# A change to a kernel

A Trainium2 kernel in raw Bass. Each change is traced through the code before it is run; then its result is given, and at the end why.

## The inputs

From the reference program:

~~~python
D_MODEL = 1024
BATCH = 1
SEQ = 256
DEPTH = 2
HEAD_DIM = 64
A_HEADS = 6
A_KV_HEADS = 2
A_GROUP = A_HEADS // A_KV_HEADS
A_WIDTH = A_HEADS * HEAD_DIM
CMP_BLOCK = 32
CMP_STRIDE = 16
SEL_BLOCK = 64
N_SELECT = 16
WINDOW = 512
NSA_Q_BLOCK = 64
FORCE = 1e4
B_HEADS = 4
B_WIDTH = B_HEADS * HEAD_DIM
CONV_K = 4
MLSTM_CHUNK = 64
C_HEADS = 6
C_NOPE = 64
C_ROPE = 32
C_V = 64
C_WIDTH = C_HEADS * C_V
Q_RANK = 192
KV_RANK = 128
ROPE_THETA = 10000.0
ATTN_Q_BLOCK = 128
D_MIX = A_WIDTH + B_WIDTH + C_WIDTH
REL_BUCKETS = 32
REL_MAX_DIST = 128
N_GROUPS = 4
EXPERTS_PER_GROUP = 8
N_EXPERTS = N_GROUPS * EXPERTS_PER_GROUP
TOP_K_INNER = 2
D_EXPERT = 256
EPS = 1e-6
NEG = -1e30
IN_SPLITS = (A_WIDTH, 3 * 2 * A_KV_HEADS * HEAD_DIM, 3 * A_HEADS,
             2 * B_WIDTH, B_WIDTH, 2 * B_HEADS, B_WIDTH,
             Q_RANK, KV_RANK, C_ROPE)
D_IN = 384 + 768 + 18 + 512 + 256 + 8 + 256 + 192 + 128 + 32
kernel_name = 'hybrid_nsa_mlstm_mla_hmoe'
~~~

The reference program's inputs, by name, type and shape:

~~~text
x: float32 [1, 256, 1024]
positions: int32 [1, 256]
rel_bias: float32 [32, 6]
norm1_g: float32 [2, 1024]
w_in: float32 [2, 1024, 2554]
nsa_cmp_pe: float32 [2, 2, 32, 64]
nsa_cmp_w1: float32 [2, 2, 32, 64, 64]
nsa_cmp_w2: float32 [2, 2, 64, 64]
nsa_q_norm: float32 [2, 64]
nsa_k_norm: float32 [2, 64]
nsa_out_norm: float32 [2, 384]
mlstm_conv: float32 [2, 4, 512]
mlstm_i_bias: float32 [2, 4]
mlstm_f_bias: float32 [2, 4]
mlstm_out_norm: float32 [2, 256]
mla_q_a_norm: float32 [2, 192]
mla_w_uq: float32 [2, 192, 576]
mla_kv_a_norm: float32 [2, 128]
mla_w_ukv: float32 [2, 128, 768]
mla_qk_norm: float32 [2, 2, 96]
mla_out_norm: float32 [2, 384]
w_out: float32 [2, 1024, 1024]
norm2_g: float32 [2, 1024]
moe_w_group: float32 [2, 1024, 4]
moe_b_group: float32 [2, 4]
moe_w_expert: float32 [2, 1024, 32]
moe_b_expert: float32 [2, 32]
moe_w_gate: float32 [2, 32, 1024, 256]
moe_w_up: float32 [2, 32, 1024, 256]
moe_w_down: float32 [2, 32, 256, 1024]
~~~

## The kernel

This version passes the check below. Parts that the changes do not touch are left out, as marked.

~~~python
from contextlib import ExitStack
import concourse.bass as bass
from concourse import mybir
ALU = mybir.AluOpType
ACT = mybir.ActivationFunctionType
AX = mybir.AxisListType
F32 = mybir.dt.float32
I32 = mybir.dt.int32
U32 = mybir.dt.uint32
P = 128
D = 1024
KM = D // P
SEQ = 256
CH = SEQ // P
DEPTH = 2
HD = 64
AH, AKV = 6, 2
AG = AH // AKV
AW = AH * HD
BH = 4
BW = BH * HD
CHD = 6
NOPE, ROPE = 64, 32
QK = NOPE + ROPE
QR, KVR = 192, 128
QRC = QR // 2
CMP_L, CMP_S = 32, 16
NCMP = (SEQ - CMP_L) // CMP_S + 1
CONV_K = 4
NG, EPG = 4, 8
NE = NG * EPG
FE = 256
NSLOT = 2 * SEQ
WIN = 64
NEX = NE - 1
NJOB = 8
EPS = 1e-6
NEG = -1e30
LOWEST = -3.0e38
BIASW = 384
C_KV, C_GATE, C_BQK, C_BV = AW, 1152, 1170, 1682
O_BV = C_BV - 512
O_IF, O_O, O_DQ = O_BV + BW, O_BV + BW + 8, O_BV + 2 * BW + 8
O_DKV, O_KR, PROJ = O_DQ + QR, O_DQ + QR + KVR, O_DQ + QR + KVR + ROPE
W_IN_ITEMS = [(1682, 2194), (2194, 2554), (0, 512), (512, 1170), (1170, 1682)]
SLOT = KM * 768
NSLOTS = 3
E0 = len(W_IN_ITEMS) + 2
ITEM_DMAS = [1, 1, 3, 1, 1, 1, 1] + [2] * NEX
JOB_SLOT = (E0 + NEX) % NSLOTS
JOB = NEX % 3
# ... lines 52 to 59 left out
N_GROUPS_ATT = 9
FILLERS = [[["kcT"], [], ["clog"]],
# ... lines 62 to 68 left out
def group_uses():
    uses = []
    for s in range(N_GROUPS_ATT + 2):
        if s == 6:
            uses += [(f, 7) for f in FILLERS[s][0]]
        if s < N_GROUPS_ATT:
            uses += [(f"LA{s}", 2 * (s % 2)), (f"LB{s}", 2 * (s % 2) + 1)]
        if s != 6:
            uses += [(f, 7) for f in FILLERS[s][0]]
        if 1 <= s <= N_GROUPS_ATT:
            uses += [(f"PA{s - 1}", 4), (f"PB{s - 1}", 5)]
        uses += [(f, 7) for f in FILLERS[s][1]]
        if s >= 2:
            uses += [(f"O{s - 2}", 6)]
        uses += [(f, 7) for f in FILLERS[s][2]]
    return uses
BANK_USES = [(f"xT{i}", i) for i in range(4)]
for _i, _n in enumerate(
        ["T3c0", "T3c1", "T4c0", "T4c1", "T0c0", "dqT", "dkvT", "ifT", "params", "T0c1", "uq00", "uq01", "uq10", "uq11",
         "ukv00", "ukv01", "ukv10", "ukv11", "umT", "mB0", "mB1", "T1ac0", "T1ac1", "T1b", "cmp0", "cmp1", "F01", "hid",
         "qT0", "qT1", "qT2", "kT0", "kT1", "F23", "comp"]):
    BANK_USES.append((_n, (4 + _i) % 8))
BANK_USES += group_uses()
BANK_USES += [(f"yT{i}", i) for i in range(4)] + [("wo00", 4), ("wo10", 5), ("wo01", 6), ("wo11", 7)]
BANK_USES += [(f"nT{i}", i) for i in range(4)] + [("rout", 4), ("rank", 5)]
BANK_USES += [(f"xs{m}", (6 + m) % 8) for m in range(8)] + [("cw0", 6), ("cw1", 7)]
BANK_USES += [(f"ys{i}", i) for i in range(8)] + [("fo00", 0), ("fo01", 1), ("fo10", 2), ("fo11", 3)]
PER_BANK = [sum(b == k for _, b in BANK_USES) for k in range(8)]
USE = {}
# ... lines 98 to 100 left out
def landed_at(item):
    s = item % NSLOTS
    return s, 16 * sum(ITEM_DMAS[j] for j in range(s, item + 1, NSLOTS))
DOWN_PER_LAYER = [16 * len(range((s - E0) % NSLOTS, NEX, NSLOTS)) for s in range(NSLOTS)]
LANDED_PER_LAYER = [16 * sum(ITEM_DMAS[s::NSLOTS]) for s in range(NSLOTS)]
def trunk(nc, t, out):
    x_in, positions, rel_bias = t["x"], t["positions"], t["rel_bias"]
    ctx = ExitStack()
    with ctx:
        def sb(name, shape, dt=F32):
            return ctx.enter_context(nc.sbuf_tensor(name, shape, dt))
        waits_passed = ctx.enter_context(nc.semaphore("waits_passed"))
        def settle(eng):
            eng.sem_inc(waits_passed, 1)
        class Signal:
            def __init__(self, name, per, credit=0):
                self.sem = ctx.enter_context(nc.semaphore(name))
                self.per, self.credit = per, credit
            def at(self, lay, k):
                return lay * self.per + (k + self.credit)
        x = sb("x", [P, CH, D])
        ring = sb("ring", [P, NSLOTS, SLOT])
        cst = sb("cst", [P, C128_W])
        ident = cst[:, 0:128]
        def const(name):
            a, w = C128_AT[name]
            return cst[:, a:a + w]
# ... lines 128 to 154 left out
        st = sb("st", [P, 256])
        ARENA = 23480
        arena = sb("arena", [P, ARENA + 1032])
        at = [0]
        def carve(*shape, parts=P, start=None):
            n = 1
            for s in shape:
                n *= s
            a = at[0] if start is None else start
            if start is None:
                at[0] = a + n
            v = arena[0:parts, a:a + n]
            if len(shape) == 1:
                return v
            names = "abcde"[:len(shape)]
            kw = {names[i]: shape[i] for i in range(len(shape))}
            return v.rearrange(f"p ({' '.join(names)}) -> p {' '.join(names)}", **kw)
        xn = carve(CH, KM, P)
        y = carve(CH, D, start=0)
        xT_at = at[0]
        xT = carve(KM, SEQ)
        moe_at = at[0]
        LP = [carve(768, start=xT_at), carve(768, start=xT_at + 768)]
        proj = carve(CH, PROJ)
# ... lines 179 to 190 left out
        qk = carve(4, SEQ)
# ... lines 192 to 194 left out
        ebuf = arena[:, ARENA:ARENA + 4 * SEQ].rearrange("p (k n) -> p k n", k=4)
# ... lines 196 to 203 left out
        PT = [carve(6, P, start=pt_at), carve(6, P, start=pt_at + 768)]
        eo = carve(CH, BW)
# ... lines 206 to 219 left out
        at[0] = moe_at
# ... lines 221 to 223 left out
        S = carve(CH, NSLOT)
# ... lines 225 to 253 left out
        bias_out = arena[0:AH, ARENA + 520:ARENA + 1032]
# ... lines 255 to 259 left out
        pos_i = sb("pos_i", [P, CH], I32)
        PS = ctx.enter_context(nc.psum_tensor("PS", [P, 8, 512], F32))
        bias_rows = nc.dram_tensor("bias_rows", [AH, P, 513], F32, kind="Internal").ap()
        filled = [Signal(f"bank{b}_filled", PER_BANK[b]) for b in range(8)]
        evacuated = [Signal(f"bank{b}_evacuated", PER_BANK[b], credit=1) for b in range(8)]
        landed = [ctx.enter_context(nc.semaphore(f"slot{s}_landed")) for s in range(NSLOTS)]
        down_landed = [ctx.enter_context(nc.semaphore(f"slot{s}_down_landed")) for s in range(NSLOTS)]
        n_att_dmas, n_moe_dmas = 19, 5
        att_params = ctx.enter_context(nc.semaphore("att_params"))
        moe_params = ctx.enter_context(nc.semaphore("moe_params"))
        x_loaded = ctx.enter_context(nc.semaphore("x_loaded"))
        table_dma = ctx.enter_context(nc.semaphore("table_dma"))
        setup_dma = ctx.enter_context(nc.semaphore("setup_dma"))
        bias_dma = ctx.enter_context(nc.semaphore("bias_dma"))
        setup_mem = ctx.enter_context(nc.semaphore("setup_mem"))
        pe_setup = ctx.enter_context(nc.semaphore("pe_setup"))
        vec_setup = ctx.enter_context(nc.semaphore("vec_setup"))
        angles_ready = ctx.enter_context(nc.semaphore("angles_ready"))
        act_setup = ctx.enter_context(nc.semaphore("act_setup"))
        vec_step = ctx.enter_context(nc.semaphore("vec_step"))
        act_step = ctx.enter_context(nc.semaphore("act_step"))
        pool_step = ctx.enter_context(nc.semaphore("pool_step"))
        out_dma = ctx.enter_context(nc.semaphore("out_dma"))
        x_new = Signal("x_new", 1, credit=1)
        sums1 = Signal("sums1", 1)
        sums2 = Signal("sums2", 1)
        sumsy = Signal("sumsy", 1)
        sumsc = Signal("sumsc", 1)
        head_sums = {n: Signal(f"{n}_sums", 1) for n in ("mla", "nsa_q", "nsa_k", "cmp_k", "mlstm")}
# ... lines 289 to 300 left out
        vblk_ready = Signal("vblk_ready", 1)
        clog_pre = Signal("clog_pre", 1)
        clog_exp = Signal("clog_exp", 1)
        conv_done = Signal("conv_done", 1)
        conv_exp = Signal("conv_exp", 1)
        qk_ready = Signal("qk_ready", 1)
        f_abs = Signal("f_abs", 1)
        f_log = Signal("f_log", 1)
# ... lines 309 to 315 left out
        eo_ready = Signal("eo_ready", 1)
# ... lines 317 to 319 left out
        p_exp = Signal("p_exp", N_GROUPS_ATT)
        y_scaled = Signal("y_scaled", 1)
        y_all = Signal("y_all", 1)
        x_mid = Signal("x_mid", 1)
        ge_pre = Signal("ge_pre", 1)
        ge_exp = Signal("ge_exp", 1)
        e2_pre = Signal("e2_pre", 1)
# ... lines 327 to 348 left out
        def is_filled(lay, use):
            b, k = USE[use]
            return filled[b].sem, filled[b].at(lay, k)
        def is_evacuated(lay, use):
            b, k = USE[use]
            return evacuated[b].sem, evacuated[b].at(lay, k)
        def is_free(lay, use):
            b, k = USE[use]
            return evacuated[b].sem, evacuated[b].at(lay, k - 1)
        def bank(use):
            return PS[:, USE[use][0], :]
        def has_landed(lay, item, extra=0):
            s, v = landed_at(item)
            return landed[s], lay * LANDED_PER_LAYER[s] + v + extra
        def job_counts(eng):
            return (eng.value_load(jobs_i[0:1, 2 * NJOB:2 * NJOB + 1], min_val=1, max_val=NJOB),
                    eng.value_load(jobs_i[0:1, 2 * NJOB + 1:2 * NJOB + 2], min_val=0, max_val=NJOB * DEPTH))
        def job_entry(eng, column, it, most):
            return eng.value_load(jobs_i[0:1, bass.ds(it + column * NJOB, 1)], min_val=0, max_val=most)
        def wait_job(eng, name, g, unit=1):
            eng.wait_ge(job[name].sem, g * unit + job[name].credit)
        def w_in_view(item):
            a, b = W_IN_ITEMS[item]
            return ring[:, item % NSLOTS, 0:KM * (b - a)].rearrange("p (m n) -> p m n", m=KM)
        w_cmp1 = ring[:, 2, KM * 512:KM * 512 + 2 * 16 * HD].rearrange("p (s j f) -> p s j f", s=2, j=16)
        def w_out_view(half):
            return ring[:, (5 + half) % NSLOTS, 0:KM * 512].rearrange("p (m n) -> p m n", m=KM)
        def w_gu(s):
            return ring[:, s, 0:KM * 2 * FE].rearrange("p (g m f) -> p g m f", g=2, m=KM)
        def w_dn(s):
            return ring[:, s, KM * 2 * FE:SLOT].rearrange("p (f d) -> p f d", f=2)
        SETUP_LOADS = 3
        PHASE_SETUP = 16 * SETUP_LOADS
        def att_load(eng, l):
            def go(dst, src):
                eng.dma_start(dst, src, allow_slow_non_contiguous=True).then_inc(att_params, 16)
            go(g1[:, :], t["norm1_g"].rearrange("l (p m) -> l p m", m=KM)[l])
            go(gq[:, :], t["nsa_q_norm"].unsqueeze(2)[l])
# ... lines 387 to 404 left out
        def moe_load(eng, l):
            def go(dst, src):
                eng.dma_start(dst, src, allow_slow_non_contiguous=True).then_inc(moe_params, 16)
            go(g2[:, :], t["norm2_g"].rearrange("l (p m) -> l p m", m=KM)[l])
            go(w_rout[:, :, 0:NG], t["moe_w_group"].rearrange("l (p m) n -> l p m n", m=KM)[l])
            go(w_rout[:, :, NG:], t["moe_w_expert"].rearrange("l (p m) n -> l p m n", m=KM)[l])
            go(b_rout[:, 0:NG], t["moe_b_group"].unsqueeze(1)[l].broadcast_to([P, NG]))
            go(b_rout[:, NG:], t["moe_b_expert"].unsqueeze(1)[l].broadcast_to([P, NE]))
        block = ctx.enter_context(nc.Block())
        @block.sync
        def _(sp):
            sp.dma_start(x[:, :, :], x_in.rearrange("b (c p) d -> p (b c) d", c=CH)).then_inc(x_loaded, 16)
            sp.dma_start(table_in[0:32], rel_bias).then_inc(table_dma, 16)
            sp.dma_start(buckets, t["c33"]).then_inc(table_dma, 16)
            sp.dma_start(cst[:, :], t["c128"]).then_inc(setup_dma, 16)
            sp.dma_start(sel4[:, :], t["c4"]).then_inc(setup_dma, 16)
            sp.dma_start(pos_i[:, :], positions.rearrange("b (c p) -> p (b c)", c=CH),
                         allow_slow_non_contiguous=True).then_inc(setup_dma, 16)
            def load_gate_up(q, s, landing):
                for k, name in enumerate(("moe_w_gate", "moe_w_up")):
                    sp.dma_start(w_gu(s)[:, k], t[name].rearrange("l e (p m) f -> (l e) p m f", m=KM)[q])\
                        .then_inc(landing, 16)
            def load_down(q, s, landing):
                sp.dma_start(w_dn(s), t["moe_w_down"].rearrange("l e (m p) d -> (l e) p m d", m=2)[q])\
                    .then_inc(landing, 16)
            def load_expert(lay, e, s, first=False):
                if not first:
                    sp.wait_ge(gu_done.sem, gu_done.at(lay, e - 2))
                load_gate_up(lay * NE + e, s, landed[s])
                if not first:
                    sp.wait_ge(y_full.sem, y_full.at(lay, e - 2))
                load_down(lay * NE + e, s, down_landed[s])
            with sp.Fori(0, DEPTH) as lay:
# ... lines 438 to 440 left out
                for i, (a, b) in enumerate(W_IN_ITEMS):
                    sp.wait_ge(*used[i])
                    settle(sp)
                    src = t["w_in"].rearrange("l (p m) n -> l p m n", m=KM)[lay][:, :, a:b]
                    sp.dma_start(w_in_view(i), src).then_inc(landed[i % NSLOTS], 16)
                    if i == 0:
                        att_load(sp, lay)
                    if i == 2:
                        src = t["nsa_cmp_w1"].rearrange("l s (j b) d f -> l s (b d) j f", b=2)[lay]
                        for k in range(2):
                            sp.dma_start(w_cmp1[:, k], src[k]).then_inc(landed[2], 16)
                moe_load(sp, lay)
                for half in range(2):
                    sp.wait_ge(*is_filled(lay, ["hid", "T1b"][half]))
                    src = t["w_out"].rearrange("l (p m) n -> l p m n", m=KM)[lay][:, :, 512 * half:512 * half + 512]
                    sp.dma_start(w_out_view(half), src).then_inc(landed[(5 + half) % NSLOTS], 16)
                for e, use in enumerate(["F23", "wo10", "wo11"]):
                    sp.wait_ge(*is_filled(lay, use))
# ... lines 459 to 479 left out
        def _(pool):
            for s in credited:
                pool.sem_inc(s.sem, s.credit)
            n = [0]
            def link(ins):
                n[0] += 1
                ins.then_inc(pool_step, 1)
                pool.wait_ge(pool_step, n[0])
            for i, (dst, value) in enumerate(((ones[:, :], 1.0), (eps_col[:, :], EPS), (g_mq[NOPE:QK, :], 1.0),
                                              (g_mk[NOPE:QK, :], 1.0), (table_in[32:33], 1.0))):
                pool.memset(dst, value).then_inc(setup_mem, 1)
                pool.wait_ge(setup_mem, i + 1)
            pool.wait_ge(vec_setup, 1)
            pool.dma_start(bias_rows[:, :, 0:512], bias_out.unsqueeze(1).broadcast_to([AH, P, 512])).then_inc(bias_dma, 16)
            pool.wait_ge(bias_dma, 16)
            skew = bass.AP(tensor=bias_rows.tensor, offset=P - 1, ap=[[512, P], [P * 513, AH], [1, BIASW]])
            pool.dma_start(bias_t[:, :, :], skew).then_inc(bias_dma, 16)
            with pool.Fori(0, DEPTH) as lay:
                pool.sem_clear(pool_step)
                n[0] = 0
                pool.wait_ge(xn_ready.sem, xn_ready.at(lay, 2))
                settle(pool)
                link(pool.memset(v_aug[:, :, :, HD:HD + 1], 1.0))
                link(pool.memset(cmp_x[:, :, 2, :], 0.0))
                pool.sem_inc(cmp_zero.sem, 1)
                pool.wait_ge(*is_filled(lay, "mB1"))
                settle(pool)
                pool.memset(conv_in[:, :, 0:CONV_K - 1], 0.0).then_inc(conv_zero.sem, 1)
                pool.wait_ge(xn_ready.sem, xn_ready.at(lay, 4))
                settle(pool)
                link(pool.memset(xs[:, :, NSLOT:], 0.0))
                pool.memset(ysT[:, :, NSLOT:], 0.0).then_inc(xs_pad.sem, 1)
                pool.wait_ge(w_ready.sem, w_ready.at(lay, 1))
                settle(pool)
                for c in range(CH):
                    link(pool.tensor_scalar(tmpC, const("iota"), st[:, 128 + 2 * c:129 + 2 * c],
                                            st[:, 132 + 2 * c:133 + 2 * c], ALU.is_equal, ALU.mult))
                    link(pool.tensor_scalar(Cw[:, c, :], const("iota"), st[:, 129 + 2 * c:130 + 2 * c],
                                            st[:, 133 + 2 * c:134 + 2 * c], ALU.is_equal, ALU.mult))
                    ins = pool.tensor_tensor(Cw[:, c, :], Cw[:, c, :], tmpC, ALU.add)
                    if c == 0:
                        link(ins)
                    else:
                        ins.then_inc(cw_ready.sem, 1)
        @block.tensor
        def _(pe):
            pe.wait_ge(table_dma, 32)
            pe.wait_ge(setup_mem, 5)
            pe.matmul(PS[0:AH, 0, :], table_in, buckets, start=True, stop=True).then_inc(pe_setup, 1)
            pe.wait_ge(setup_dma, PHASE_SETUP)
            pe.wait_ge(vec_setup, 1)
            with pe.Fori(0, DEPTH) as lay:
                def free(use):
                    pe.wait_ge(*is_free(lay, use))
                def fill(ins, use):
                    ins.then_inc(filled[USE[use][0]].sem, 1)
                def turn_tokens(prefix):
                    for i in range(4):
                        use = f"{prefix}{i}"
                        free(use)
                        for k in range(2):
                            for c in range(CH):
                                a = k * SEQ + c * P
                                m = pe.transpose(bank(use)[:, a:a + P], xn[:, c, 2 * i + k, :], ident)
                        fill(m, use)
# ... lines 545 to 548 left out
                def project(use, item, a, b, c, at0=0):
                    w = w_in_view(item)
                    o = W_IN_ITEMS[item][0]
                    for m in range(KM):
                        ins = pe.matmul(bank(use)[:, at0:at0 + b - a], xT[:, m, c * P:(c + 1) * P],
                                        w[:, m, a - o:b - o], start=(m == 0), stop=(m == KM - 1))
                    return ins
                def project_chunk(use, item, a, b, c):
                    free(use)
                    fill(project(use, item, a, b, c), use)
                def project_features(use, i):
                    free(use)
                    for k in range(2):
                        for m in range(KM):
                            ins = pe.matmul(bank(use)[:, k * SEQ:(k + 1) * SEQ],
                                            w_in_view(4)[:, m, (2 * i + k) * P:(2 * i + k + 1) * P], xT[:, m, :],
                                            start=(m == 0), stop=(m == KM - 1))
                    fill(ins, use)
# ... lines 567 to 739 left out
                def operands(g, k):
                    hh = 2 * (g % 3) + k
                    if g < 6:
                        b = g // 3
                        return qT[:, hh, :], kT[:, b, hh // AG, :]
                    return mqT[:, hh, :], mkT[:, hh, :]
                def values(g, k, c):
                    hh = 2 * (g % 3) + k
                    if g < 6:
                        a = C_KV + (g // 3 + 1) * 256 + 128 + (hh // AG) * HD
                        return proj[:, c, a:a + HD]
                    return vC[:, c, hh, :]
# ... lines 752 to 765 left out
                def turn_weights(g):
                    pe.wait_ge(p_exp.sem, p_exp.at(lay, g + 1))
                    free(f"PA{g}")
                    for i in range(4):
                        m = pe.transpose(bank(f"PA{g}")[:, i * P:(i + 1) * P],
                                         LP[g % 2][:, 256 + i * P:256 + (i + 1) * P], ident)
                    fill(m, f"PA{g}")
                    free(f"PB{g}")
                    for i in range(2):
                        m = pe.transpose(bank(f"PB{g}")[:, i * P:(i + 1) * P], LP[g % 2][:, i * P:(i + 1) * P], ident)
                    fill(m, f"PB{g}")
                def weighted(g):
                    pe.wait_ge(*is_evacuated(lay, f"PA{g}"))
                    pe.wait_ge(*is_evacuated(lay, f"PB{g}"))
                    free(f"O{g}")
                    for c in range(CH):
                        for k in range(2):
                            o = bank(f"O{g}")[:, (c * 2 + k) * HD:(c * 2 + k + 1) * HD]
                            for s in range(c + 1):
                                i = 4 + k if c == 0 else 2 * k + s
                                m = pe.matmul(o, PT[g % 2][:, i, :], values(g, k, s), start=(s == 0), stop=(s == c))
                    fill(m, f"O{g}")
# ... lines 788 to 813 left out
                for i in range(4):
                    pe.wait_ge(*is_evacuated(lay, f"yT{i}"))
                for half in range(2):
                    pe.wait_ge(*has_landed(lay, 5 + half))
                    for c in range(CH):
                        use = f"wo{c}{half}"
                        free(use)
                        for m in range(KM):
# ... lines 822 to 851 left out
                def gate_up(u, s, ms):
                    for m in ms:
                        for k in range(2):
                            ins = pe.matmul(PS[k * WIN:(k + 1) * WIN, u % 3, 0:FE], xw[u % 3][:, m, :],
                                            w_gu(s)[:, :, m, k * P:(k + 1) * P], start=(m == 0), stop=(m == KM - 1))
                    return ins
                def turn_h():
                    return pe.transpose(PS[:, 3, 0:P], h, ident)
                def down(u, s):
                    for mm in range(KM):
                        for f in range(2):
                            ins = pe.matmul(PS[:, 4 + u % 3, mm * WIN:(mm + 1) * WIN], w_dn(s)[:, f, mm * P:(mm + 1) * P],
                                            hT[:, f, :], start=(f == 0), stop=(f == 1))
                    return ins
                def start(e, u, extra):
                    pe.wait_ge(xw_ready.sem, xw_ready.at(lay, e + 1))
                    pe.wait_ge(*has_landed(lay, E0 + u, extra))
                def finish_turn(e):
                    pe.wait_ge(h_ready.sem, h_ready.at(lay, e + 1))
                    pe.wait_ge(hT_ready.sem, hT_ready.at(lay, e))
                    turn_h().then_inc(hT_full.sem, 1)
                def finish_down(e, u, turn):
                    s = (E0 + u) % NSLOTS
                    pe.wait_ge(down_landed[s], lay * DOWN_PER_LAYER[s] + (turn + 1) * 16)
                    pe.wait_ge(hT_ready.sem, hT_ready.at(lay, e + 1))
                    pe.wait_ge(y_stored.sem, y_stored.at(lay, e - 2))
                    down(u, s).then_inc(y_full.sem, 1)
# ... lines 879 to 939 left out
        def _(act):
            act.preload_act_table_set("trig_and_small")
            act.wait_ge(setup_dma, PHASE_SETUP)
            act.wait_ge(angles_ready, 1)
            act.wait_ge(setup_mem, 5)
            act.activation(sinn[:, :, :], st[:, 64:96].rearrange("p (c f) -> p c f", c=CH), ACT.Sin).then_inc(act_setup, 1)
            act.activation(cosn[:, :, :], st[:, 96:128].rearrange("p (c f) -> p c f", c=CH), ACT.Sin).then_inc(act_setup, 1)
            with act.Fori(0, DEPTH) as lay:
                def evac(dst, src, use, last=True, **kw):
                    ins = act.activation(dst, src, ACT.Copy, **kw)
                    if last:
                        ins.then_inc(evacuated[USE[use][0]].sem, 1)
                def full(use):
                    act.wait_ge(*is_filled(lay, use))
                def square_sums(dst, src, to):
                    return act.activation(dst, src, ACT.Square, accum_out=to)
                steps = [0]
                def step(ins):
                    steps[0] += 1
                    ins.then_inc(act_step, 1)
                    act.wait_ge(act_step, steps[0])
                def root(v, width, sig=None):
                    step(act.activation(v, v, ACT.Ln, bias=eps_col[0:v.shape[0], :], scale=1.0 / width))
                    ins = act.activation(v, v, ACT.Exp, scale=-0.5)
                    if sig is not None:
                        ins.then_inc(sig.sem, 1)
                act.sem_clear(act_step)
                act.preload_act_table_set("natural_log_exp_and_others")
                act.wait_ge(x_loaded, 16)
                act.wait_ge(x_new.sem, x_new.at(lay, 0))
                square_sums(y[:, 0, :], x[:, 0, :], st[:, 0:1])
                step(square_sums(y[:, 1, :], x[:, 1, :], st[:, 1:2]))
                root(st[:, 0:2], D, sums1)
                act.wait_ge(gains.sem, gains.at(lay, 1))
                for i in (0, 1):
                    full(f"xT{i}")
# ... lines 976 to 993 left out
                    m = act.activation(v_aug[:, c, :, 0:HD], proj[:, c, O_BV:O_BV + BW].rearrange("p (h d) -> p h d", h=BH),
                                       ACT.Copy)
                m.then_inc(va_ready.sem, 1)
                act.activation(eo[:, :, :], proj[:, :, O_O:O_O + BW], ACT.Exp, scale=-1.0).then_inc(eo_ready.sem, 1)
                full("T0c0")
                evac(proj[:, 0, 0:512], bank("T0c0"), "T0c0")
                full("dqT")
# ... lines 1001 to 1003 left out
                step(act.activation(rowe, rowa, ACT.Exp, scale=-1.0))
                act.activation(rowa, rowe, ACT.Ln, bias=1.0).then_inc(f_log.sem, 1)
                for c in range(CH):
                    full(f"uq{c}0")
# ... lines 1008 to 1029 left out
                act.wait_ge(*is_evacuated(lay, "T1b"))
                act.activation(gates[:, :, :], proj[:, :, C_GATE:C_GATE + 18], ACT.Exp, scale=-1.0).then_inc(gate_e.sem, 1)
                act.wait_ge(cmp_zero.sem, cmp_zero.at(lay, 1))
                full("cmp0")
# ... lines 1034 to 1042 left out
                act.wait_ge(hid_pre.sem, hid_pre.at(lay, 1))
                act.activation(hid_e[:, :, :], hid_b[:, :, :], ACT.Exp, scale=-1.0).then_inc(hid_exp.sem, 1)
                for i in (0, 1):
                    full(f"qT{i}")
                    evac(qT[:, 2 * i:2 * i + 2, :], bank(f"qT{i}")[0:HD, :].rearrange("p (k n) -> p k n", k=2), f"qT{i}",
                         scale=gqs[:, :])
                full("kT0")
                evac(kT[:, 0, :, :], bank("kT0")[0:HD, :].rearrange("p (k n) -> p k n", k=2), "kT0", scale=gk[:, :])
                act.wait_ge(head_sums["cmp_k"].sem, head_sums["cmp_k"].at(lay, 1))
                root(st[0:30, 4:5], HD, head_roots["cmp_k"])
                def between(s):
                    if s == 0:
                        act.wait_ge(clog_pre.sem, clog_pre.at(lay, 1))
                        act.activation(clog[:, :, :, :], clog[:, :, :, :], ACT.Exp).then_inc(clog_exp.sem, 1)
                        act.wait_ge(conv_done.sem, conv_done.at(lay, 1))
                        act.activation(ebuf, qk[:, :, :], ACT.Exp, scale=-1.0).then_inc(conv_exp.sem, 1)
                    if s == 1:
                        full("cPT")
                        evac(cPT, bank("cPT")[0:90, 0:SEQ], "cPT")
                    if s == 4:
                        act.wait_ge(head_sums["mlstm"].sem, head_sums["mlstm"].at(lay, 1))
                        root(st[:, 84:92], HD, head_roots["mlstm"])
                        full("mq0")
                        turned_q(0)
                    if s == 5:
                        for i in (1, 2):
                            full(f"mq{i}")
                            turned_q(i)
                def turned_q(i):
                    evac(mqT[:, 2 * i:2 * i + 2, :], bank(f"mq{i}")[0:QK, :].rearrange("p (k n) -> p k n", k=2), f"mq{i}",
                         scale=g_mqs[:, :])
# ... lines 1074 to 1094 left out
                for i in (0, 1):
                    full(f"yT{i}")
                    for k in range(2):
                        evac(xT[:, 2 * i + k, :], bank(f"yT{i}")[:, k * SEQ:(k + 1) * SEQ], f"yT{i}",
                             last=(k == 1), scale=gy[:, 2 * i + k:2 * i + k + 1])
                act.wait_ge(x_mid.sem, x_mid.at(lay, 1))
                for c in range(CH):
                    ins = square_sums(y[:, c, :], x[:, c, :], st[:, c:c + 1])
                step(ins)
                root(st[:, 0:2], D, sums2)
                act.wait_ge(moe_params, (lay + 1) * (16 * n_moe_dmas))
                for i in (0, 1):
                    full(f"nT{i}")
# ... lines 1108 to 1110 left out
                act.wait_ge(ge_pre.sem, ge_pre.at(lay, 1))
                act.activation(pg[:, :, 0:NG], pg[:, :, 0:NG], ACT.Exp).then_inc(ge_exp.sem, 1)
                act.wait_ge(e2_pre.sem, e2_pre.at(lay, 1))
                act.activation(st[:, 140:142], st[:, 138:140], ACT.Exp).then_inc(e2_exp.sem, 1)
                act.preload_act_table_set("silu_and_others")
                for mm in range(0, KM, 2):
# ... lines 1117 to 1122 left out
                def silu(u):
                    return act.activation(sg, PS[:, u % 3, 0:P], ACT.Silu)
                def copy_hT():
                    return act.activation(hT[:, :, :], PS[:, 3, 0:P].rearrange("p (f n) -> p f n", f=2), ACT.Copy)
                def window(e, u):
                    settle(act)
                    o = act.value_load(offs_i[0:1, bass.ds(e, 1)], min_val=0, max_val=NSLOT)
                    act.wait_ge(gu_done.sem, gu_done.at(lay, e - 2))
                    act.activation(xw[u % 3], xs[:, :, bass.ds(o, WIN)], ACT.Copy).then_inc(xw_ready.sem, 1)
                def gate(e, u):
                    act.wait_ge(gu_done.sem, gu_done.at(lay, e + 1))
                    act.wait_ge(h_ready.sem, h_ready.at(lay, e))
                    silu(u).then_inc(sg_ready.sem, 1)
                    act.wait_ge(hT_full.sem, hT_full.at(lay, e + 1))
                    act.wait_ge(y_full.sem, y_full.at(lay, e))
                    copy_hT().then_inc(hT_ready.sem, 1)
# ... lines 1139 to 1170 left out
        def _(dve):
            n = [0]
            def link(ins):
                n[0] += 1
                ins.then_inc(vec_step, 1)
                dve.wait_ge(vec_step, n[0])
            dve.memset(jobs_before[:, :], 0.0)
            dve.wait_ge(pe_setup, 1)
            dve.tensor_copy(bias_out, PS[0:AH, 0, :]).then_inc(vec_setup, 1)
            TWO_PI = 6.283185307179586
            C1 = 6.28125
            C2 = 0.0019350051879882812
            C3 = TWO_PI - C1 - C2
            MAGIC = 12582912.0
            dve.wait_ge(setup_dma, PHASE_SETUP)
            posf, ang, kk = st[:, 0:2], st[:, 64:96], st[:, 96:128]
            link(dve.tensor_copy(posf, pos_i[:, :]))
# ... lines 1188 to 1193 left out
            link(dve.tensor_scalar(ang, ang, 3.1415925, -3.1415925, ALU.min, ALU.max))
            link(dve.tensor_scalar(kk, ang, 0.5, None, ALU.mult))
            dve.sem_inc(angles_ready, 1)
            dve.wait_ge(act_setup, 2)
            cosf = cosn[:, :, :].rearrange("p c f -> p (c f)")
            link(dve.tensor_tensor(cosf, cosf, cosf, ALU.mult))
            link(dve.tensor_scalar(cosf, cosf, -2.0, 1.0, ALU.mult, ALU.add))
            def bc(ap, shape):
                return ap.unsqueeze(len(ap.shape)).broadcast_to(shape)
            with dve.Fori(0, DEPTH) as lay:
                dve.sem_clear(vec_step)
                n[0] = 0
                def full(use):
                    dve.wait_ge(*is_filled(lay, use))
                def release(ins, use):
                    ins.then_inc(evacuated[USE[use][0]].sem, 1)
                def normalise_tokens(sig):
                    dve.wait_ge(sig.sem, sig.at(lay, 1))
                    for c in range(CH):
                        dve.tensor_scalar(xn[:, c], x[:, c, :].rearrange("p (q m) -> p m q", m=KM), st[:, c:c + 1], None,
                                          ALU.mult).then_inc(xn_ready.sem, 1)
                normalise_tokens(sums1)
                dve.wait_ge(att_params, (lay + 1) * (16 * n_att_dmas))
# ... lines 1217 to 1280 left out
                                      const("after").unsqueeze(1).broadcast_to([P, 2, SEQ]), ALU.add).then_inc(e_pre.sem, 1)
# ... lines 1282 to 1351 left out
                def convolve(i):
                    dve.wait_ge(*is_evacuated(lay, ["F01", "F23"][i]))
                    dve.wait_ge(conv_zero.sem, conv_zero.at(lay, 1))
                    for j in range(CONV_K):
                        for k in (2 * i, 2 * i + 1):
                            w = cols[:, 4 * j + k:4 * j + k + 1]
                            src = conv_in[:, k, j:j + SEQ]
                            if j == 0:
                                ins = dve.tensor_scalar(qk[:, k, :], src, w, None, ALU.mult)
                            else:
                                ins = dve.scalar_tensor_tensor(qk[:, k, :], src, w, qk[:, k, :], ALU.mult, ALU.add)
                        link(ins)
                convolve(0)
                full("hid")
                link(dve.tensor_copy(st[0:HD, 2:4], bank("hid")[0:HD, 30:95:64]))
                for s in range(2):
# ... lines 1368 to 1408 left out
                def between(s, at):
# ... lines 1410 to 1412 left out
                    if (s, at) == (0, 2):
# ... lines 1414 to 1421 left out
                        dve.wait_ge(*is_evacuated(lay, "clog"))
                        dve.tensor_tensor(cl, cl, bc(cmx, [P, 2 * AH, NCMP]), ALU.subtract).then_inc(clog_pre.sem, 1)
                        convolve(1)
                        dve.sem_inc(conv_done.sem, 1)
                    if (s, at) == (1, 1):
                        dve.wait_ge(clog_exp.sem, clog_exp.at(lay, 1))
                        csum = st[:, 144:156]
                        link(dve.tensor_reduce(csum, cl, AX.X, ALU.add))
                        link(dve.reciprocal(csum, csum))
                        link(dve.tensor_tensor(csum3, csum3, gates[:, :, 0:3 * AH:3], ALU.mult))
                    if (s, at) == (1, 2):
                        dve.wait_ge(conv_exp.sem, conv_exp.at(lay, 1))
                        link(dve.tensor_scalar(ebuf, ebuf, 1.0, None, ALU.add))
                        link(dve.reciprocal(ebuf, ebuf))
                        dve.tensor_tensor(qk[:, :, :], qk[:, :, :], ebuf, ALU.mult).then_inc(qk_ready.sem, 1)
                    if s == 2 and at < 2:
                        full(f"cO{at}")
# ... lines 1439 to 1451 left out
                    if (s, at) == (4, 2):
# ... lines 1453 to 1460 left out
                        link(dve.tensor_reduce(den, sqb, AX.X, ALU.add))
                        dve.sem_inc(head_sums["mlstm"].sem, 1)
                        dve.wait_ge(eo_ready.sem, eo_ready.at(lay, 1))
                        link(dve.tensor_scalar(eo[:, :, :], eo[:, :, :], 1.0, None, ALU.add))
                        link(dve.reciprocal(eo[:, :, :], eo[:, :, :]))
                        dve.wait_ge(head_roots["mlstm"].sem, head_roots["mlstm"].at(lay, 1))
                        link(dve.tensor_tensor(hb, hb, bc(den, [P, 2 * BH, HD]), ALU.mult))
                        link(dve.tensor_tensor(y[:, :, AW:AW + BW], hB, eo[:, :, :], ALU.mult))
# ... lines 1469 to 1474 left out
                def weigh_scores(i):
                    j, odd = i // 2, i % 2
                    nn = SEQ - j * P
                    full(f"SS{i}")
                    dve.wait_ge(e_exp.sem, e_exp.at(lay, 4 + 4 * j))
                    ev = (E1, E2)[j][:, odd:BH:2, :]
                    release(dve.scalar_tensor_tensor(ev, bank(f"SS{i}")[:, 0:2 * nn].rearrange("p (k n) -> p k n", k=2),
                                                     HD ** -0.5, ev, ALU.mult, ALU.mult), f"SS{i}")
                    dve.wait_ge(*is_evacuated(lay, f"SS{i}"))
                    dve.sem_inc(g_ready.sem, 1)
# ... lines 1485 to 1558 left out
                        ins = dve.tensor_scalar(xT[:, 2 * i + k, :], bank(f"yT{i}")[:, k * SEQ:(k + 1) * SEQ],
                                                gy[:, 2 * i + k:2 * i + k + 1], None, ALU.mult)
                    release(ins, f"yT{i}")
                for half in range(2):
                    for c in range(CH):
                        use = f"wo{c}{half}"
                        full(use)
                        v = x[:, c, half * 512:(half + 1) * 512]
                        release(dve.tensor_tensor(v, v, bank(use), ALU.add), use)
                dve.wait_ge(*is_evacuated(lay, "wo11"))
                dve.sem_inc(x_mid.sem, 1)
                normalise_tokens(sums2)
                dve.wait_ge(moe_params, (lay + 1) * (16 * n_moe_dmas))
                for i in (2, 3):
# ... lines 1573 to 1658 left out
                def by_expert(v):
                    return v.unsqueeze(1).broadcast_to([P, NJOB, NE])
# ... lines 1661 to 1679 left out
                def gate_times_up(u):
                    return dve.tensor_tensor(h, sg, PS[:, u % 3, P:2 * P], ALU.mult)
                def store(o, u):
                    return dve.tensor_copy(ysT[:, :, bass.ds(o, WIN)],
                                           PS[:, 4 + u % 3, :].rearrange("p (m n) -> p m n", m=KM))
                def gated(e, u):
                    dve.wait_ge(sg_ready.sem, sg_ready.at(lay, e + 1))
                    gate_times_up(u).then_inc(h_ready.sem, 1)
                def stored(e, u):
                    o = dve.value_load(offs_i[0:1, bass.ds(e, 1)], min_val=0, max_val=NSLOT)
                    dve.wait_ge(y_full.sem, y_full.at(lay, e + 1))
                    dve.wait_ge(y_stored.sem, y_stored.at(lay, e))
                    store(o, u).then_inc(y_stored.sem, 1)
# ... lines 1693 to 1723 left out
_INS = ['x', 'positions', 'rel_bias', 'norm1_g', 'w_in', 'nsa_cmp_pe', 'nsa_cmp_w1', 'nsa_cmp_w2', 'nsa_q_norm',
# ... lines 1725 to 1742 left out
    c128 = np.ascontiguousarray(np.concatenate([tab[n] for n, _ in C128], axis=1).astype(f))
# ... lines 1744 to 1753 left out
def kernel(**inputs):
# ... lines 1755 to 1762 left out
    for name, a in given.items():
        arrays[f"in_{name}"] = a
        aps[name] = nc.dram_tensor(f"in_{name}", a.shape, _mybir.dt.from_np(a.dtype), kind="ExternalInput").ap()
    out = nc.dram_tensor("out_0", (1, SEQ, D), F32, kind="ExternalOutput").ap()
# ... lines 1767 to 1770 left out
~~~

## The check

Each version is built for the chip and then run in the instruction-level simulator with its race detector on. The run must end, and the outputs must be finite and agree with the reference within bounds. A version can fail by a data race, a semaphore race, a deadlock, NaN or inf, wrong values, a read of memory that it has not written, or a refusal by the build. The simulator fills memory that was never written with NaN and refuses most reads of bytes that still belong to an earlier tile.

## Change 1, to the kernel above

~~~diff
--- before.py
+++ after.py
@@ -89,7 +89,7 @@
          "qT0", "qT1", "qT2", "kT0", "kT1", "F23", "comp"]):
     BANK_USES.append((_n, (4 + _i) % 8))
 BANK_USES += group_uses()
-BANK_USES += [(f"yT{i}", i) for i in range(4)] + [("wo00", 4), ("wo10", 5), ("wo01", 6), ("wo11", 7)]
+BANK_USES += [(f"yT{i}", i) for i in range(4)] + [("wo00", 4), ("wo01", 5), ("wo10", 6), ("wo11", 7)]
 BANK_USES += [(f"nT{i}", i) for i in range(4)] + [("rout", 4), ("rank", 5)]
 BANK_USES += [(f"xs{m}", (6 + m) % 8) for m in range(8)] + [("cw0", 6), ("cw1", 7)]
 BANK_USES += [(f"ys{i}", i) for i in range(8)] + [("fo00", 0), ("fo01", 1), ("fo10", 2), ("fo11", 3)]
@@ -172,6 +172,7 @@
         xn = carve(CH, KM, P)
         y = carve(CH, D, start=0)
         xT_at = at[0]
+        junk_x = carve(CH, D, start=xT_at)
         xT = carve(KM, SEQ)
         moe_at = at[0]
         LP = [carve(768, start=xT_at), carve(768, start=xT_at + 768)]
@@ -281,8 +282,8 @@
         pool_step = ctx.enter_context(nc.semaphore("pool_step"))
         out_dma = ctx.enter_context(nc.semaphore("out_dma"))
         x_new = Signal("x_new", 1, credit=1)
-        sums1 = Signal("sums1", 1)
-        sums2 = Signal("sums2", 1)
+        sums1 = Signal("sums1", 2)
+        sums2 = Signal("sums2", 2)
         sumsy = Signal("sumsy", 1)
         sumsc = Signal("sumsc", 1)
         head_sums = {n: Signal(f"{n}_sums", 1) for n in ("mla", "nsa_q", "nsa_k", "cmp_k", "mlstm")}
@@ -301,8 +302,8 @@
         vblk_ready = Signal("vblk_ready", 1)
         clog_pre = Signal("clog_pre", 1)
         clog_exp = Signal("clog_exp", 1)
-        conv_done = Signal("conv_done", 1)
-        conv_exp = Signal("conv_exp", 1)
+        conv_done = Signal("conv_done", 2)
+        conv_exp = Signal("conv_exp", 2)
         qk_ready = Signal("qk_ready", 1)
         f_abs = Signal("f_abs", 1)
         f_log = Signal("f_log", 1)
@@ -320,7 +321,7 @@
         p_exp = Signal("p_exp", N_GROUPS_ATT)
         y_scaled = Signal("y_scaled", 1)
         y_all = Signal("y_all", 1)
-        x_mid = Signal("x_mid", 1)
+        x_mid = Signal("x_mid", 2)
         ge_pre = Signal("ge_pre", 1)
         ge_exp = Signal("ge_exp", 1)
         e2_pre = Signal("e2_pre", 1)
@@ -414,12 +415,12 @@
         @block.sync
         def _(sp):
             sp.dma_start(x[:, :, :], x_in.rearrange("b (c p) d -> p (b c) d", c=CH)).then_inc(x_loaded, 16)
+            sp.dma_start(pos_i[:, :], positions.rearrange("b (c p) -> p (b c)", c=CH),
+                         allow_slow_non_contiguous=True).then_inc(setup_dma, 16)
+            sp.dma_start(cst[:, :], t["c128"]).then_inc(setup_dma, 16)
             sp.dma_start(table_in[0:32], rel_bias).then_inc(table_dma, 16)
             sp.dma_start(buckets, t["c33"]).then_inc(table_dma, 16)
-            sp.dma_start(cst[:, :], t["c128"]).then_inc(setup_dma, 16)
             sp.dma_start(sel4[:, :], t["c4"]).then_inc(setup_dma, 16)
-            sp.dma_start(pos_i[:, :], positions.rearrange("b (c p) -> p (b c)", c=CH),
-                         allow_slow_non_contiguous=True).then_inc(setup_dma, 16)
             def load_gate_up(q, s, landing):
                 for k, name in enumerate(("moe_w_gate", "moe_w_up")):
                     sp.dma_start(w_gu(s)[:, k], t[name].rearrange("l e (p m) f -> (l e) p m f", m=KM)[q])\
@@ -490,6 +491,7 @@
                 pool.memset(dst, value).then_inc(setup_mem, 1)
                 pool.wait_ge(setup_mem, i + 1)
             pool.wait_ge(vec_setup, 1)
+            pool.wait_ge(landed[1], 16)
             pool.dma_start(bias_rows[:, :, 0:512], bias_out.unsqueeze(1).broadcast_to([AH, P, 512])).then_inc(bias_dma, 16)
             pool.wait_ge(bias_dma, 16)
             skew = bass.AP(tensor=bias_rows.tensor, offset=P - 1, ap=[[512, P], [P * 513, AH], [1, BIASW]])
@@ -815,7 +817,8 @@
                     pe.wait_ge(*is_evacuated(lay, f"yT{i}"))
                 for half in range(2):
                     pe.wait_ge(*has_landed(lay, 5 + half))
-                    for c in range(CH):
+                for c in range(CH):
+                    for half in range(2):
                         use = f"wo{c}{half}"
                         free(use)
                         for m in range(KM):
@@ -958,6 +961,13 @@
                     steps[0] += 1
                     ins.then_inc(act_step, 1)
                     act.wait_ge(act_step, steps[0])
+                def sigmoid(dst, src, sig):
+                    step(act.activation(dst, src, ACT.Exp, scale=-1.0))
+                    step(act.activation(dst, dst, ACT.Ln, bias=1.0))
+                    act.activation(dst, dst, ACT.Exp, scale=-1.0).then_inc(sig.sem, 1)
+                def convolved(i):
+                    act.wait_ge(conv_done.sem, conv_done.at(lay, i + 1))
+                    sigmoid(ebuf[:, 2 * i:2 * i + 2], qk[:, 2 * i:2 * i + 2, :], conv_exp)
                 def root(v, width, sig=None):
                     step(act.activation(v, v, ACT.Ln, bias=eps_col[0:v.shape[0], :], scale=1.0 / width))
                     ins = act.activation(v, v, ACT.Exp, scale=-0.5)
@@ -967,9 +977,9 @@
                 act.preload_act_table_set("natural_log_exp_and_others")
                 act.wait_ge(x_loaded, 16)
                 act.wait_ge(x_new.sem, x_new.at(lay, 0))
-                square_sums(y[:, 0, :], x[:, 0, :], st[:, 0:1])
-                step(square_sums(y[:, 1, :], x[:, 1, :], st[:, 1:2]))
-                root(st[:, 0:2], D, sums1)
+                for c in range(CH):
+                    step(square_sums(junk_x[:, c, :], x[:, c, :], st[:, c:c + 1]))
+                    root(st[:, c:c + 1], D, sums1)
                 act.wait_ge(gains.sem, gains.at(lay, 1))
                 for i in (0, 1):
                     full(f"xT{i}")
@@ -994,7 +1004,7 @@
                     m = act.activation(v_aug[:, c, :, 0:HD], proj[:, c, O_BV:O_BV + BW].rearrange("p (h d) -> p h d", h=BH),
                                        ACT.Copy)
                 m.then_inc(va_ready.sem, 1)
-                act.activation(eo[:, :, :], proj[:, :, O_O:O_O + BW], ACT.Exp, scale=-1.0).then_inc(eo_ready.sem, 1)
+                sigmoid(eo[:, :, :], proj[:, :, O_O:O_O + BW], eo_ready)
                 full("T0c0")
                 evac(proj[:, 0, 0:512], bank("T0c0"), "T0c0")
                 full("dqT")
@@ -1046,6 +1056,7 @@
                     full(f"qT{i}")
                     evac(qT[:, 2 * i:2 * i + 2, :], bank(f"qT{i}")[0:HD, :].rearrange("p (k n) -> p k n", k=2), f"qT{i}",
                          scale=gqs[:, :])
+                convolved(0)
                 full("kT0")
                 evac(kT[:, 0, :, :], bank("kT0")[0:HD, :].rearrange("p (k n) -> p k n", k=2), "kT0", scale=gk[:, :])
                 act.wait_ge(head_sums["cmp_k"].sem, head_sums["cmp_k"].at(lay, 1))
@@ -1054,16 +1065,15 @@
                     if s == 0:
                         act.wait_ge(clog_pre.sem, clog_pre.at(lay, 1))
                         act.activation(clog[:, :, :, :], clog[:, :, :, :], ACT.Exp).then_inc(clog_exp.sem, 1)
-                        act.wait_ge(conv_done.sem, conv_done.at(lay, 1))
-                        act.activation(ebuf, qk[:, :, :], ACT.Exp, scale=-1.0).then_inc(conv_exp.sem, 1)
+                        convolved(1)
                     if s == 1:
                         full("cPT")
                         evac(cPT, bank("cPT")[0:90, 0:SEQ], "cPT")
                     if s == 4:
+                        full("mq0")
+                        turned_q(0)
                         act.wait_ge(head_sums["mlstm"].sem, head_sums["mlstm"].at(lay, 1))
                         root(st[:, 84:92], HD, head_roots["mlstm"])
-                        full("mq0")
-                        turned_q(0)
                     if s == 5:
                         for i in (1, 2):
                             full(f"mq{i}")
@@ -1097,11 +1107,10 @@
                     for k in range(2):
                         evac(xT[:, 2 * i + k, :], bank(f"yT{i}")[:, k * SEQ:(k + 1) * SEQ], f"yT{i}",
                              last=(k == 1), scale=gy[:, 2 * i + k:2 * i + k + 1])
-                act.wait_ge(x_mid.sem, x_mid.at(lay, 1))
-                for c in range(CH):
-                    ins = square_sums(y[:, c, :], x[:, c, :], st[:, c:c + 1])
-                step(ins)
-                root(st[:, 0:2], D, sums2)
+                for c in range(CH):
+                    act.wait_ge(x_mid.sem, x_mid.at(lay, c + 1))
+                    step(square_sums(junk_x[:, c, :], x[:, c, :], st[:, c:c + 1]))
+                    root(st[:, c:c + 1], D, sums2)
                 act.wait_ge(moe_params, (lay + 1) * (16 * n_moe_dmas))
                 for i in (0, 1):
                     full(f"nT{i}")
@@ -1175,8 +1184,6 @@
                 ins.then_inc(vec_step, 1)
                 dve.wait_ge(vec_step, n[0])
             dve.memset(jobs_before[:, :], 0.0)
-            dve.wait_ge(pe_setup, 1)
-            dve.tensor_copy(bias_out, PS[0:AH, 0, :]).then_inc(vec_setup, 1)
             TWO_PI = 6.283185307179586
             C1 = 6.28125
             C2 = 0.0019350051879882812
@@ -1194,6 +1201,8 @@
             link(dve.tensor_scalar(ang, ang, 3.1415925, -3.1415925, ALU.min, ALU.max))
             link(dve.tensor_scalar(kk, ang, 0.5, None, ALU.mult))
             dve.sem_inc(angles_ready, 1)
+            dve.wait_ge(pe_setup, 1)
+            dve.tensor_copy(bias_out, PS[0:AH, 0, :]).then_inc(vec_setup, 1)
             dve.wait_ge(act_setup, 2)
             cosf = cosn[:, :, :].rearrange("p c f -> p (c f)")
             link(dve.tensor_tensor(cosf, cosf, cosf, ALU.mult))
@@ -1208,8 +1217,8 @@
                 def release(ins, use):
                     ins.then_inc(evacuated[USE[use][0]].sem, 1)
                 def normalise_tokens(sig):
-                    dve.wait_ge(sig.sem, sig.at(lay, 1))
                     for c in range(CH):
+                        dve.wait_ge(sig.sem, sig.at(lay, c + 1))
                         dve.tensor_scalar(xn[:, c], x[:, c, :].rearrange("p (q m) -> p m q", m=KM), st[:, c:c + 1], None,
                                           ALU.mult).then_inc(xn_ready.sem, 1)
                 normalise_tokens(sums1)
@@ -1361,6 +1370,7 @@
                             else:
                                 ins = dve.scalar_tensor_tensor(qk[:, k, :], src, w, qk[:, k, :], ALU.mult, ALU.add)
                         link(ins)
+                    dve.sem_inc(conv_done.sem, 1)
                 convolve(0)
                 full("hid")
                 link(dve.tensor_copy(st[0:HD, 2:4], bank("hid")[0:HD, 30:95:64]))
@@ -1422,7 +1432,6 @@
                         dve.wait_ge(*is_evacuated(lay, "clog"))
                         dve.tensor_tensor(cl, cl, bc(cmx, [P, 2 * AH, NCMP]), ALU.subtract).then_inc(clog_pre.sem, 1)
                         convolve(1)
-                        dve.sem_inc(conv_done.sem, 1)
                     if (s, at) == (1, 1):
                         dve.wait_ge(clog_exp.sem, clog_exp.at(lay, 1))
                         csum = st[:, 144:156]
@@ -1430,9 +1439,7 @@
                         link(dve.reciprocal(csum, csum))
                         link(dve.tensor_tensor(csum3, csum3, gates[:, :, 0:3 * AH:3], ALU.mult))
                     if (s, at) == (1, 2):
-                        dve.wait_ge(conv_exp.sem, conv_exp.at(lay, 1))
-                        link(dve.tensor_scalar(ebuf, ebuf, 1.0, None, ALU.add))
-                        link(dve.reciprocal(ebuf, ebuf))
+                        dve.wait_ge(conv_exp.sem, conv_exp.at(lay, 2))
                         dve.tensor_tensor(qk[:, :, :], qk[:, :, :], ebuf, ALU.mult).then_inc(qk_ready.sem, 1)
                     if s == 2 and at < 2:
                         full(f"cO{at}")
@@ -1461,8 +1468,6 @@
                         link(dve.tensor_reduce(den, sqb, AX.X, ALU.add))
                         dve.sem_inc(head_sums["mlstm"].sem, 1)
                         dve.wait_ge(eo_ready.sem, eo_ready.at(lay, 1))
-                        link(dve.tensor_scalar(eo[:, :, :], eo[:, :, :], 1.0, None, ALU.add))
-                        link(dve.reciprocal(eo[:, :, :], eo[:, :, :]))
                         dve.wait_ge(head_roots["mlstm"].sem, head_roots["mlstm"].at(lay, 1))
                         link(dve.tensor_tensor(hb, hb, bc(den, [P, 2 * BH, HD]), ALU.mult))
                         link(dve.tensor_tensor(y[:, :, AW:AW + BW], hB, eo[:, :, :], ALU.mult))
@@ -1559,14 +1564,15 @@
                         ins = dve.tensor_scalar(xT[:, 2 * i + k, :], bank(f"yT{i}")[:, k * SEQ:(k + 1) * SEQ],
                                                 gy[:, 2 * i + k:2 * i + k + 1], None, ALU.mult)
                     release(ins, f"yT{i}")
-                for half in range(2):
-                    for c in range(CH):
+                for c in range(CH):
+                    for half in range(2):
                         use = f"wo{c}{half}"
                         full(use)
                         v = x[:, c, half * 512:(half + 1) * 512]
                         release(dve.tensor_tensor(v, v, bank(use), ALU.add), use)
-                dve.wait_ge(*is_evacuated(lay, "wo11"))
-                dve.sem_inc(x_mid.sem, 1)
+                    dve.wait_ge(*is_evacuated(lay, f"wo{c}0"))
+                    dve.wait_ge(*is_evacuated(lay, f"wo{c}1"))
+                    dve.sem_inc(x_mid.sem, 1)
                 normalise_tokens(sums2)
                 dve.wait_ge(moe_params, (lay + 1) * (16 * n_moe_dmas))
                 for i in (2, 3):
~~~

### Trace

1. The hunks, in order.
- BANK_USES: wo01 moves to bank 5, wo10 to bank 6.
- `junk_x = carve(CH, D, start=xT_at)`: new view on the arena.
- sums1, sums2, conv_done, conv_exp, x_mid: per-layer count 1 becomes 2.
- SP setup DMAs reordered (pos_i, cst, tables, sel4).
- Pool: added wait `landed[1] >= 16` before the bias_rows DMA.
- PE: both w_out halves are awaited first, then c is outer and half inner.
- ACT: sigmoid and convolved helpers; sums per chunk into junk_x; eo through sigmoid; convolved(0) after qT1, convolved(1) in between(0); mq0 ahead of the mlstm root; sums2 per chunk.
- DVE: bias_out copy later; normalise waits per chunk; conv_done inside convolve; the +1/reciprocal pairs for ebuf and eo removed; residual loop c-outer with x_mid per chunk.

2. Banks. PE, DVE and the table all run wo00, wo01, wo10, wo11 on banks 4, 5, 6, 7. Each bank has one wo use per layer, so PER_BANK is unchanged. SP loads expert 1 (item 8, slot 2) after wo10 is filled, and expert 2 (item 9, slot 0) after wo11. Half 0 of w_out lies in slot 5 % 3 = 2 and its last reader is wo10; half 1 lies in slot 0 and its last reader is wo11. The new order keeps both facts, and PE matmuls complete in program order, so the ring overwrite is closed.

3. Can PE's two early landing waits block? SP issues both w_out loads after "hid" and "T1b" are filled, which precede attention. Neither depends on a wo use. No cycle.

4. Setup. DVE raises angles_ready after linked operations, then waits pe_setup. PE's first matmul waits table_dma 32 and setup_mem 5, neither of which needs DVE. ACT waits angles_ready and raises act_setup to 2. DVE then proceeds. setup_dma is awaited only at 48, its full total, so the order of its three DMAs is free; table_dma is awaited at 32.

5. Pool's new wait. Item 1 is the first load into slot 1 and adds 16. SP needs `used[1]`, whose definition is left out; Pool's credit increments precede the new wait. Item 4 is the next load into slot 1, and the printed lines do not show its wait. A value of 16 can come only from item 1 if slot 1 is reused after PE has read it. Nothing printed fails here.

6. Does the earlier ebuf write hit bias_out? ebuf is arena ARENA..ARENA+1024, bias_out is ARENA+520..ARENA+1032, so they overlap. Pool waits bias_dma 16 after the DMA that reads bias_out, and later raises cmp_zero. ACT waits `cmp_zero.at(lay, 1)` before cmp0, ahead of convolved(0). That closes layer 0. Other aliases near ARENA are in omitted lines.

7. Convolution counts. Layer 0: convolve(0) raises conv_done to 1, convolve(1) to 2; ACT waits 1, then 2. ACT raises conv_exp to 1 and 2; DVE waits 2. Layer 1: 3 and 4 on each. The halves are ebuf[:, 0:2] and [:, 2:4], with the first two activations of each sigmoid waited through act_step. DVE issues convolve(0) before its hid work, and ACT reaches convolved(0) after hid_pre, so neither waits backwards. The result exp(-ln(1+exp(-x))) is the sigmoid; qk is multiplied by it with no reciprocal. eo matches as well, and the DVE waits for eo_ready remain.

8. mq0 before the mlstm sums: does PE's mq0 depend on the mlstm root? The filler lines that decide are left out, so no claim follows.

9. junk_x size. CH·D = 2 × 1024 = 2048 words; xT is KM·SEQ = 8 × 256 = 2048 words at the same start. So junk_x[:, 0] is exactly xT[:, 0:4, :], and junk_x[:, 1] is xT[:, 4:8, :]. The carve with an explicit start moves no cursor.

10. sums1 use. At layer start, ACT writes junk_x before xT is filled. The xT evacuations follow PE's transposes of xn. DVE writes xn[:, 1] only after sums1 = 2, and turn_tokens transposes both chunks for each xT bank, so the evacuations to xT follow both junk writes. In layer 1, x_new orders the start after the previous layer's expert outputs, long after that layer's xT reads. Closed.

11. sums2 use. What does xT hold then? ACT and DVE evacuate yT0..yT3 into xT with the gain gy. PE waits for all four evacuations and then runs wo{c}{half} against w_out. The matmul line itself is left out, but those waits immediately ahead and the contents of xT make xT its token operand, at columns c·128..c·128+127.

12. First trip, c = 0. PE fills wo00 and wo01. DVE does both adds, waits for both evacuations and raises x_mid to 1. ACT waits `x_mid.at(lay, 0 + 1)` = 1 and writes Square results into junk_x[:, 0, :], which is xT[:, 0:4, :] for all 256 columns. Has PE finished with xT? wo10 and wo11 still have to read xT[:, m, 128:256] for m = 0..7. Their banks 6 and 7 do not depend on ACT's sums. The only edges to ACT come from wo00 and wo01.

13. Is there another edge that holds ACT? Before x_mid it waits for yT0 and yT1 full, which precede every wo matmul. The step and root waits are on ACT's own counter. Nothing awaits wo10 or wo11. Before the change, x_mid was raised only after the wo11 evacuation, and the junk went to y; both protections are gone. The engines are independent, and the Trainium skill's architecture page calls unsynchronised concurrent access to the same memory a hazard.

14. Second trip, c = 1. ACT waits x_mid 2, which follows the wo10 and wo11 evacuations, so junk_x[:, 1] is safe. DVE's xn[:, 0] write, after sums2 = 1, no longer meets a junk write in y, and the yT transposes have finished. The unordered pair is only junk_x[:, 0] against PE's c = 1 reads of xT[:, 0:4].

15. Weighing. The squares could also corrupt the second chunk's residual, giving wrong values, but the missing order exists on every schedule and in layer 0 already. The forecast is a data race in SBUF between ACT's square into junk_x chunk 0 and PE's wo10/wo11 operand reads of xT. The omitted matmul line and filler order leave a small remainder.

Verdict before the run: it fails with a data race (chance of passing: 4 in 100).

### Result

The version failed with a data race.

~~~text
RaceCondition: Single-core race (core 0)
WRITE(arena) without proper synchronization with prior op READ(arena) which is PE instruction #468, but this WRITE is only synchronized with PE instructions through #459.
Prior Instruction I-1350 :  PE Matmult wait:S[bank7_evacuated]>=R[PE_tmp_1157] out=[dt.float32@PS_set+3584:[[4096, 128], [1, 512]]] in=[dt.float32@ring_set:[[18432, 128], [1, 512]], dt.float32@arena_set+2176:[[24512, 128], [1, 128]]] start_tensor_calc=True stop_tensor_calc=False tile_size=(128, 128) tile_position=(0, 0) 
Current Instruction I-2196 : ACT Activation wait:S[x_mid]>=R[Activation_tmp_2033] out=[dt.float32@arena_set+2048:[[24512, 128], [1, 1024]], dt.float32@st_set:[[256, 128], [1, 1]]] in=[dt.float32@x_set:[[2048, 128], [1, 1024]], 0, 1, 0] func=ActivationFunctionType.Square  update:S[act_step]++1
~~~

## Trying a fix

Step 12 found it: the ACT Square held by `x_mid` writes arena+2048, 1024 words, chunk 0 of `junk_x`. The bank 7 Matmult (wo11) reads arena+2176, which is `xT[:, 0, 128:256]`. Repair: second-norm squares need dead storage; `y[:, c, :]` coincides with the not-yet-written `xn[:, c]`.

~~~diff
--- before.py
+++ after.py
@@ -1110,5 +1110,5 @@
                 for c in range(CH):
                     act.wait_ge(x_mid.sem, x_mid.at(lay, c + 1))
-                    step(square_sums(junk_x[:, c, :], x[:, c, :], st[:, c:c + 1]))
+                    step(square_sums(y[:, c, :], x[:, c, :], st[:, c:c + 1]))
                     root(st[:, c:c + 1], D, sums2)
                 act.wait_ge(moe_params, (lay + 1) * (16 * n_moe_dmas))
~~~

The `yT` transposes precede wo00, so `x_mid` 1 already orders the last reads of `y`. Chunk c covers the same 1024 words as `xn[:, c]`, and DVE writes those only after `sums2` c + 1, so the overlap of chunks stays safe. No count or space changes. The remaining risk is a hidden fault later in the run, in the MoE part or in layer 1, where `junk_x` still serves the first norm; it weighs lightly. Chance of passing: 89 in 100.

The patched version passed the check.

The run confirms that the second-norm squares no longer race with the wo11 reads. It does not test each hunk alone, and the patched version was not run on a chip. The patch cures the fault: the early `x_mid` and the new loop order stay, and it gives up only `junk_x` as scratch for the second norm. That the `yT` transposes read `y` is a guess at left-out lines. Nothing printed needs a second mend.

## Why change 1 failed

The deciding rule comes from the message: a write must be ordered after the prior read of the same words. The first kernel had two protections here. It wrote the squares to `y`, and it raised `x_mid` after wo11. Either is enough, so restoring `y` alone keeps the early signal.

A chip would be exposed too: the Trainium skill's architecture page says that engines run in parallel and that unsynchronised access is a real hazard.

The trace in hindsight. The forecast was right. Step 12 decided it, with step 9's alias. Step 13's "Nothing awaits wo10 or wo11" is false as worded: SP waits for `["F23", "wo10", "wo11"]` to be filled, and DVE calls `full(use)` on both. What holds is that ACT's first square follows no such wait. Step 11 inferred the operand from a left-out matmul line, and the message confirms it. Steps 5, 8 and part of 10 rest on left-out lines. The new `landed[1]` wait, the mq0 order, the shared ebuf space and step 10's `junk_x` use for the first norm all stand in the patched version, so the check accepts them together there. No second fault showed.

To carry over. When a signal is split per chunk so that a consumer starts earlier, or the consumer's scratch output is moved, check the scratch range against every read and write of those words that other engines may still have to make for the remaining chunks, and find the wait that orders each one.
